# A change to a kernel

A Trainium2 kernel in raw Bass. Each change is traced through the code before it is run; then its result is given, and at the end why.

## The inputs

From the reference program:

~~~python
D_MODEL = 1024
BATCH = 1
SEQ = 256
DEPTH = 2
CHUNK = 64
PLE_DIM = 256
EPS = 1e-6
N_EVEN = (DEPTH + 1) // 2
N_ODD = DEPTH // 2
MIX_WIDTH = D_MODEL
A_HEADS = 8
A_HEAD_DIM = MIX_WIDTH // 2 // A_HEADS
A_WIDTH = A_HEADS * A_HEAD_DIM
GMLP_BLOCK = 128
B_WIDTH = MIX_WIDTH - A_WIDTH
CONV_W = 3
AB_IN = 2 * A_WIDTH + 3 * B_WIDTH
C_HEAD_DIM = 128
C_HEADS = D_MODEL // C_HEAD_DIM
C_WIDTH = C_HEADS * C_HEAD_DIM
D_FF = ((8 * D_MODEL // 3 + 127) // 128) * 128
N_EXPERTS = 8
TOP_K = 2
E_FF = 7 * D_MODEL // 2
kernel_name = "hybrid_gmlp_shortconv_hgrn2_moe_trunk"
_drawn_inputs = setup_inputs
def setup_inputs(seed: int = 0) -> dict:
    key = jax.random.key(seed)
    ks = iter(jax.random.split(key, 32))
    f32 = jnp.float32
    def nrm(shape, scale):
        return jax.random.normal(next(ks), shape, f32) * scale
    return {
        "x": nrm((BATCH, SEQ, D_MODEL), 1.0),
        "p": nrm((DEPTH, BATCH, SEQ, PLE_DIM), 1.0),
        "norm_g": 1.0 + nrm((DEPTH, 4, D_MODEL), 0.1),
        "w_in_ab": nrm((N_EVEN, D_MODEL, AB_IN), D_MODEL ** -0.5),
        "a_ln_g": 1.0 + nrm((N_EVEN, A_WIDTH), 0.1),
        "a_ln_b": nrm((N_EVEN, A_WIDTH), 0.1),
        "a_ws": nrm((N_EVEN, A_HEADS, GMLP_BLOCK, GMLP_BLOCK), GMLP_BLOCK ** -0.5),
        "a_bs": 1.0 + nrm((N_EVEN, A_HEADS, GMLP_BLOCK), 0.1),
        "b_conv": nrm((N_EVEN, CONV_W, B_WIDTH), CONV_W ** -0.5),
        "w_out_ab": nrm((N_EVEN, MIX_WIDTH, D_MODEL), MIX_WIDTH ** -0.5),
        "ffn_w_gu": nrm((N_EVEN, D_MODEL, 2 * D_FF), D_MODEL ** -0.5),
        "ffn_w_down": nrm((N_EVEN, D_FF, D_MODEL), D_FF ** -0.5),
        "w_in_c": nrm((N_ODD, D_MODEL, 4 * C_WIDTH), D_MODEL ** -0.5),
        "lb_param": nrm((DEPTH, C_WIDTH), 0.5),
        "c_onorm_g": 1.0 + nrm((N_ODD, C_WIDTH), 0.1),
        "w_out_c": nrm((N_ODD, C_WIDTH, D_MODEL), C_WIDTH ** -0.5),
        "w_router": nrm((N_ODD, D_MODEL, N_EXPERTS), D_MODEL ** -0.5),
        "b_router": nrm((N_ODD, N_EXPERTS), 0.01),
        "e_w_gu": nrm((N_ODD, N_EXPERTS, D_MODEL, 2 * E_FF), D_MODEL ** -0.5),
        "e_w_down": nrm((N_ODD, N_EXPERTS, E_FF, D_MODEL), E_FF ** -0.5),
        "ple_w_proj": nrm((DEPTH, PLE_DIM, D_MODEL), PLE_DIM ** -0.5),
        "ple_w_gate": nrm((DEPTH, D_MODEL, D_MODEL), D_MODEL ** -0.5),
    }
def setup_inputs(seed=0):
    import zlib
    import numpy as np
    out = dict(_drawn_inputs(seed))
    spreads = {}
    factors = {}
    for name, (base, spread) in spreads.items():
        noise = np.random.default_rng([zlib.crc32(name.encode()), seed]).standard_normal(out[name].shape)
        drawn = base * np.exp(spread * noise) if base else spread * noise
        out[name] = __import__('jax').numpy.asarray(drawn.astype(out[name].dtype))
    for name, factor in factors.items():
        out[name] = (out[name] * factor).astype(out[name].dtype)
    return out
~~~

## The kernel

This version passes the check below. Parts that the changes do not touch are left out, as marked.

~~~python
from contextlib import ExitStack
import concourse.bass as bass
from concourse import mybir
ALU = mybir.AluOpType
ACT = mybir.ActivationFunctionType
AXX = mybir.AxisListType.X
F32 = mybir.dt.float32
F32R = mybir.dt.float32r
BF16 = mybir.dt.bfloat16
I32 = mybir.dt.int32
U8 = mybir.dt.uint8
P = 128
RING = 6
RAW = 3
GW = 2048
HW = GW // 2
N = 512
EPS = 1e-6
V_N00, V_N02, V_N10, V_N12, V_LB0, V_LB1, V_ABS, V_CONV, V_ROWS = 0, 8, 16, 24, 32, 40, 48, 56, 68
def trunk(nc, x_d, p_d, norm_g, w_in_ab, a_ln_g, a_ln_b, a_ws, a_bs, b_conv, w_out_ab, ffn_w_gu,
          ffn_w_down, w_in_c, lb_param, c_onorm_g, w_out_c, w_router, b_router, e_w_gu, e_w_down,
          ple_w_proj, ple_w_gate, out_d):
    _, SEQ, D = x_d.shape
    T = SEQ // P
    KT = D // P
    HK = KT // 2
    FF = ffn_w_down.shape[1]
    FB = FF // 256
    E = e_w_down.shape[1]
    EF = e_w_down.shape[2]
    EU = EF // N
    ITEM = 6 * EU
    XTRA = T * P * 2 // (P + 1)
    ITEMS = E + XTRA
    HEADS, HD = 8, 128
    AH, AD = a_ws.shape[1], a_ln_g.shape[1] // a_ws.shape[1]
    AW = AH * AD
    G_AB = 0
    G_OUT = G_AB + 2 * 5
    G_FFN = G_OUT + 4
    G_PLE0 = G_FFN + 3 * FB
    G_INC = G_PLE0 + 5
    G_OUTC = G_INC + 16
    G_MOE = G_OUTC + 4
    assert G_MOE % RING == 0 and ITEM % RING == 0 and G_MOE % RAW == 0
    with ExitStack() as ctx:
        def sb(name, shape, dt=F32):
            return ctx.enter_context(nc.sbuf_tensor(name, shape, dt))
        def sem(name):
            return ctx.enter_context(nc.semaphore(name))
        raw = sb("raw", [P, RAW, GW])
        w_hi = sb("w_hi", [P, RING, GW], F32R)
        w_lo = sb("w_lo", [P, RING, GW], F32R)
        x = sb("x", [P, T, D])
        xn = sb("xn", [P, T, D])
        xT_hi = sb("xT_hi", [P, KT, SEQ], F32R)
        xT_lo = sb("xT_lo", [P, KT, SEQ], F32R)
        gain = sb("gain", [P, D])
        hT_hi = sb("hT_hi", [P, N], F32R)
        hT_lo = sb("hT_lo", [P, N], F32R)
        SC = sb("SC", [P, 9 * 1024 + 8])
        ident = sb("ident", [P, P])
        ones = sb("ones", [P, P])
        before = sb("before", [P, P])
# ... lines 65 to 67 left out
        junk = sb("junk", [P, T * D], BF16)
        vcol = sb("vcol", [P, V_ROWS])
# ... lines 70 to 72 left out
        ss = sb("ss", [P, 8])
        nr = sb("nr", [P, 3, 16])
        lbc = sb("lbc", [P, 4, HEADS])
        rt = sb("rt", [P, 384])
# ... lines 77 to 80 left out
        PS = ctx.enter_context(nc.psum_tensor("PS", [P, 8, N], F32))
        def area(k, n=1):
            return SC[:, 1024 * k:1024 * (k + n)]
# ... lines 84 to 95 left out
        conv = area(6).rearrange("p (k s) -> p k s", k=HK)
# ... lines 97 to 102 stand in the diff
        pgate = area(6, 2)
# ... lines 104 to 112 left out
        oo = area(0, 2).rearrange("p (t n) -> p t n", t=T)
        osq = area(2, 2)
        gg = xn
# ... lines 116 to 137 stand in the diff
        gate_act = sem("gate_act")
        f_evac, q_evac, i_evac, g_evac = (
            sem("f_evac"), sem("q_evac"), sem("i_evac"), sem("g_evac"))
# ... lines 141 to 143 left out
        o_done, o_sq, o_ready = sem("o_done"), sem("o_sq"), sem("o_ready")
# ... lines 145 to 154 left out
        def _(sp):
            def load(g, src, turns=0):
                for s in range(2):
                    part = slice(s * HW, (s + 1) * HW)
                    if g >= RAW:
# ... lines 160 to 166 stand in the diff
                    load(g, w_in_ab[2 * c + h])
# ... lines 168 to 233 left out
        def _(pool):
            count = [0]
            def step(ins):
                count[0] += 1
                ins.then_inc(pool_step, 1)
                pool.wait_ge(pool_step, count[0])
# ... lines 240 to 260 left out
            for n, v in enumerate(gains):
# ... lines 262 to 266 left out
                if n == 4:
                    pool.dma_start(pn[:, :, :], p_d[1, 0].rearrange("(t p) n -> p t n", p=P)).then_inc(p_full, 16)
        @block.tensor
        def _(pe):
            def split_matmul(out, a_hi, a_lo, b_hi, b_lo, start, stop):
# ... lines 272 to 295 stand in the diff
            pe.wait_ge(ws_full, 16)
# ... lines 297 to 307 stand in the diff
            for k in range(HK):
# ... lines 309 to 329 left out
            for k in range(HK):
                for t in range(T):
                    c = (k % 2) * SEQ + t * P
                    m = pe.transpose(PS[:, 2 + k // 2, c:c + P], ya[:, t, k * P:(k + 1) * P], ident[:, :])
# ... lines 334 to 343 stand in the diff
            def ffn_gu(g, turns=0):
                half_granule(g, 0, 0, True, False, turns)
                half_granule(g + 1, 0, 1, False, True, turns)
            def ffn_turn(n):
                pe.wait_ge(h_ready, n)
                hv = hh.rearrange("p (t q r) -> p t r q", t=T, r=2)
                for r in range(2):
                    for t in range(T):
# ... lines 352 to 358 stand in the diff
                    for c in range(2):
# ... lines 360 to 380 stand in the diff
                    pe.wait_ge(acc_done, last_item * T + 3 * T)
                for kk in range(2):
                    for t in range(T):
                        c = (kk * T + t) * P
                        m = pe.transpose(PS[:, 3, c:c + P], pn[:, t, kk::2], ident[:, :])
                m.then_inc(pT_psum, 1)
                pe.wait_ge(pT_ready, layer + 1)
                for kk in range(2):
                    pe.wait_ge(lo_done, turns * 2 * RING + (2 * g + kk + 1))
                    for c in range(2):
                        for t in range(T):
                            a = slice((kk * T + t) * P, (kk * T + t + 1) * P)
                            w = slice(kk * D + c * N, kk * D + (c + 1) * N)
# ... lines 394 to 408 stand in the diff
                    pe.wait_ge(*evac)
                half_granule(G_INC + n, c % 2, h, h == 0, h == 1)
# ... lines 411 to 417 left out
            def level(n):
                pe.wait_ge(qk_ready, n + 1)
                for hd in range(HEADS):
                    for t in range(T):
                        tok = slice(t * P, (t + 1) * P)
                        c = (hd % 2) * SEQ + t * P
# ... lines 424 to 431 stand in the diff
            turn_heads(f_nat, fT_psum)
# ... lines 433 to 460 left out
            for t in range(T):
                for hd in range(HEADS):
                    o = PS[:, 2 * t + hd // 4, (hd % 4) * P:(hd % 4 + 1) * P]
                    m = pe.matmul(o, attn[:, hd, t, :], iv[:, t, hd * HD:(hd + 1) * HD], start=True, stop=(t == 0),
                                  skip_group_check=True)
# ... lines 466 to 483 stand in the diff
                                     wr_hi[:, k, :], wr_lo[:, k, :], k == 0, k == KT - 1)
# ... lines 485 to 573 left out
            last_item = pe.value_load(itab[0:1, 0:1], min_val=E - 1, max_val=ITEMS - 1)
# ... lines 575 to 578 left out
            item(last_item, True)
# ... lines 580 to 586 stand in the diff
                for s in range(2):
                    part = slice(s * HW, (s + 1) * HW)
                    if g >= RING:
                        act.wait_ge(used, turns * 2 * RING + (2 * (g - RING) + s + 1))
                    act.wait_ge(raw_full[g % RAW][s], turns * (16 * RING // RAW) + 16 * (g // RAW + 1))
                    act.activation(w_hi[:, g % RING, part], raw[:, g % RAW, part], ACT.Copy).then_inc(hi_done, 1)
            def product(g, turns=0):
                act.wait_ge(used, turns * 2 * RING + 2 * g)
# ... lines 595 to 633 stand in the diff
            product(G_AB + 2)
# ... lines 635 to 642 left out
            act.activation(cT[:, :, 2:SEQ + 2], PS[:, 2:4, :].rearrange("p b (k s) -> p (b k) s", k=2),
                           ACT.Copy).then_inc(cT_ready, 1)
# ... lines 645 to 662 stand in the diff
            def hT(n):
                act.wait_ge(hT_psum, n)
                act.activation(hT_hi[:, :], PS[:, 2, :], ACT.Copy).then_inc(hT_act, 1)
# ... lines 666 to 669 left out
            with act.Fori(0, (FB - 1) // 2) as it:
                for j in range(2):
                    hi(21 + 3 * j, it)
                    hi(22 + 3 * j, it)
                    product(G_FFN + 4 + 3 * j, it)
# ... lines 675 to 701 stand in the diff
            his(59, 61)
            product(G_INC + 4)
            act.activation(f_nat[:, :, N:D], PS[:, 2:4, :], ACT.Copy).then_inc(f_evac, 1)
# ... lines 705 to 727 left out
            act.activation(gg[:, :, 0:N], PS[:, 0:2, :], ACT.Silu).then_inc(g_evac, 1)
            his(70, 72)
# ... lines 730 to 745 stand in the diff
                act.wait_ge(gat_done, n * 2)
                for k in range(KT):
                    m = act.activation(xT_hi[:, k, 0:P], PS[:, 6 + k // 4, (k % 4) * P:(k % 4 + 1) * P], ACT.Copy,
                                       scale=vcol[:, V_N12 + k:V_N12 + k + 1])
# ... lines 750 to 789 left out
            with act.Fori(0, last_item) as i:
                item(i, False)
# ... lines 792 to 802 stand in the diff
            def step(ins):
                count[0] += 1
                ins.then_inc(dve_step, 1)
                dve.wait_ge(dve_step, count[0])
            def lo(g, turns=0):
                for s in range(2):
                    part = slice(s * HW, (s + 1) * HW)
                    dve.wait_ge(hi_done, turns * 2 * RING + (2 * g + s + 1))
                    dve.tensor_tensor(w_lo[:, g % RING, part], raw[:, g % RAW, part], w_hi[:, g % RING, part].bitcast(F32),
                                      ALU.subtract).then_inc(lo_done, 1)
# ... lines 813 to 869 stand in the diff
            l0, l1 = vcol[:, V_LB0:V_LB0 + 8], vcol[:, V_LB1:V_LB1 + 8]
# ... lines 871 to 873 left out
            dve.sem_inc(exp_ask, 1)
            dve.wait_ge(s_wr, 1)
            dve.tensor_tensor(wr_lo[:, :, :], wr[:, :, :], wr_hi[:, :, :].bitcast(F32), ALU.subtract).then_inc(s_wr, 1)
# ... lines 877 to 884 stand in the diff
            step(dve.tensor_tensor(xr_, ii, ir, ALU.bitwise_xor))
# ... lines 886 to 911 left out
            dve.wait_ge(used, 2 * (G_AB + 6))
            dve.tensor_tensor(xb, PS[:, 4:6, :], xb, ALU.mult).then_inc(c_ready, 1)
# ... lines 914 to 920 stand in the diff
            step(dve.tensor_tensor(vc, vc, lng.unsqueeze(1).broadcast_to([P, T, AW]), ALU.mult))
            dve.tensor_tensor(vc, vc, lnb.unsqueeze(1).broadcast_to([P, T, AW]), ALU.add).then_inc(vn_ready, 1)
# ... lines 923 to 925 left out
            for tap in range(3):
                for k in range(HK):
                    w = vcol[:, V_CONV + tap * HK + k:V_CONV + tap * HK + k + 1]
                    src = cT[:, k, tap:tap + SEQ]
                    if tap == 0:
                        m = dve.tensor_scalar(conv[:, k, :], src, w, None, ALU.mult)
                    else:
                        m = dve.scalar_tensor_tensor(out=conv[:, k, :], in0=src, scalar=w, in1=conv[:, k, :],
                                                     op0=ALU.mult, op1=ALU.add)
# ... lines 935 to 941 stand in the diff
                cols = slice(h * AD, (h + 1) * AD)
# ... lines 943 to 957 stand in the diff
                dve.tensor_tensor(hh.rearrange("p (t n) -> p t n", t=T), sg.rearrange("p (t n) -> p t n", t=T),
# ... lines 959 to 971 left out
            def pT(n):
# ... lines 973 to 995 stand in the diff
                m = dve.tensor_scalar(fT[:, hd, :], fT[:, hd, :], lbc[:, 1, hd:hd + 1], lbc[:, 0, hd:hd + 1],
# ... lines 997 to 1035 left out
            dve.sem_inc(qk_ready, 1)
            dve.wait_ge(g_evac, 2)
            dve.wait_ge(gain_full, 48)
# ... lines 1039 to 1058 stand in the diff
            pair = rt[:, 128:128 + E * E].rearrange("p (a b) -> p a b", a=E)
# ... lines 1060 to 1187 left out
            item(last_item, True)
# ... lines 1189 to 1198 stand in the diff
def granules(w, sides=1, columns=512):
# ... lines 1200 to 1228 left out
~~~

## The check

Each version is built for the chip and then run in the instruction-level simulator with its race detector on. The run must end, and the outputs must be finite and agree with the reference within bounds. A version can fail by a data race, a semaphore race, a deadlock, NaN or inf, wrong values, a read of memory that it has not written, or a refusal by the build. The simulator fills memory that was never written with NaN and refuses most reads of bytes that still belong to an earlier tile. The race detector takes semaphore waits and drains, with what follows from them, as order. Queue order serves between TensorE's matmuls and transposes, except in the row-tile case below; on another engine it does not order a compute instruction's write after an earlier compute instruction's read, whatever the distance. It also counts as data races, when nothing orders them, two engines on one PSUM bank and 32-partition quadrant, reads included; two matmuls from different row tiles of one tiling mode into one bank and quadrant; and two Pool instructions in which different Q7 cores both read or both write the same 16 partitions, the cores being counted from each operand's start partition. A wait on an engine's compute instruction covers its earlier compute instructions. Most reads of SBUF or PSUM bytes last written under another tensor's name are refused, padding included.

## Change 1, to the kernel above

~~~diff
--- before.py
+++ after.py
@@ -97,6 +97,7 @@
         ybT = area(7).rearrange("p (k s) -> p k s", k=HK)
         uu = xn[:, 0, :].rearrange("p (t n) -> p t n", t=T)
         ya = xn[:, 1, :].rearrange("p (t n) -> p t n", t=T)
+        yg = (area(5).rearrange("p (c n) -> p c n", c=2), area(8).rearrange("p (c n) -> p c n", c=2))
         sg = SC[:, 3 * 1024:3 * 1024 + N]
         hh = SC[:, 3 * 1024 + N:4 * 1024]
         pn = SC[:, 4 * 1024 + 512:5 * 1024].rearrange("p (t n) -> p t n", t=T)
@@ -116,22 +117,25 @@
         acc = area(0, 2).rearrange("p (t n) -> p t n", t=T)
         ye_hi, ye_lo = xT_hi[:, :, P:2 * P], xT_lo[:, :, P:2 * P]
         sel = SC[:, 4 * 1024:4 * 1024 + T * P].rearrange("p (t c) -> p t c", t=T)
+        x_full = [sem(f"x_full{t}") for t in range(T)]
         raw_full = [(sem(f"raw_full{i}a"), sem(f"raw_full{i}b")) for i in range(RAW)]
         hi_done, lo_done, used = sem("hi_done"), sem("lo_done"), sem("used")
         gain_full, gain_free = sem("gain_full"), sem("gain_free")
-        x_full, small_full, ws_full, ln_full, p_full = (
-            sem("x_full"), sem("small_full"), sem("ws_full"), sem("ln_full"), sem("p_full"))
+        small_full, ws_full, ln_full, p_full = (
+            sem("small_full"), sem("ws_full"), sem("ln_full"), sem("p_full"))
         consts, seg_in = sem("consts"), sem("seg_in")
         s_vT, s_vcol, s_wsT, s_wsE, s_wr = sem("vrow_turned"), sem("vcol_ready"), sem("ws_turned"), sem("wsT_ready"), sem("wr_split")
         xT_psum, xT_act, xT_ready = sem("xT_psum"), sem("xT_act"), sem("xT_ready")
         xn_ready = sem("xn_ready")
         ss_ready, rstd_ready = sem("ss_ready"), sem("rstd_ready")
+        y_squared, weighed = sem("y_squared"), sem("weighed")
         x_ready = sem("x_ready")
         v_gelu, vn_ready, xb_ready, c_ready, bg_ready, u_ready = (
             sem("v_gelu"), sem("vn_ready"), sem("xb_ready"), sem("c_ready"), sem("bg_ready"), sem("u_ready"))
         cT_psum, cT_ready, bgT_psum, yb_ready, gm_done, ya_ready = (
             sem("cT_psum"), sem("cT_ready"), sem("bgT_psum"), sem("yb_ready"), sem("gm_done"), sem("ya_ready"))
-        yT_psum, ybT_hi = sem("yT_psum"), sem("ybT_hi")
+        yT_psum, ybT_ready, yb_act, ya_act, yaT_ready = sem("yT_psum"), sem("ybT_ready"), sem("yb_act"), sem("ya_act"), sem("yaT_ready")
+        y_tile0 = sem("y_tile0")
         silu_done, h_ready, cur_step = sem("silu_done"), sem("h_ready"), sem("cur_step")
         hT_psum, hT_act, hT_ready = sem("hT_psum"), sem("hT_act"), sem("hT_ready")
         pT_psum, pT_act, pT_ready = sem("pT_psum"), sem("pT_act"), sem("pT_ready")
@@ -160,7 +164,7 @@
                         sp.wait_ge(lo_done, turns * 2 * RING + (2 * (g - RAW) + s + 1))
                     sp.dma_start(raw[:, g % RAW, part], src[:, part]).then_inc(raw_full[g % RAW][s], 16)
             for t in range(T):
-                sp.dma_start(x[:, t, :], x_d[0, t * P:(t + 1) * P, :]).then_inc(x_full, 16)
+                sp.dma_start(x[:, t, :], x_d[0, t * P:(t + 1) * P, :]).then_inc(x_full[t], 16)
             g = G_AB
             for c in (1, 2, 3, 4, 0):
                 for h in range(2):
@@ -272,24 +276,52 @@
                 pe.matmul(out, a_hi, b_hi, start=start, stop=False, skip_group_check=True)
                 pe.matmul(out, a_lo, b_hi, start=False, stop=False, skip_group_check=True)
                 return pe.matmul(out, a_hi, b_lo, start=False, stop=stop, skip_group_check=True)
+            banks_of = ((0, 1), (2, 3), (4, 5), (6, 7), (4, 6), (5, 7))
+            OUT = 4
+            def part(g, s, t, pair, h, first, last):
+                for j in (2 * s, 2 * s + 1):
+                    r = slice(j * N, (j + 1) * N)
+                    tok = slice(t * P, (t + 1) * P)
+                    m = split_matmul(PS[:, banks_of[pair][t], :], xT_hi[:, HK * h + j, tok], xT_lo[:, HK * h + j, tok],
+                                     w_hi[:, g % RING, r], w_lo[:, g % RING, r],
+                                     first and j == 0, last and j == HK - 1)
+                return m
             def half_granule(g, pair, h, first, last, turns=0):
                 for s in range(2):
                     pe.wait_ge(lo_done, turns * 2 * RING + (2 * g + s + 1))
-                    for t, j in ((t, j) for t in range(T) for j in (2 * s, 2 * s + 1)):
-                        r = slice(j * N, (j + 1) * N)
-                        tok = slice(t * P, (t + 1) * P)
-                        m = split_matmul(PS[:, 2 * pair + t, :], xT_hi[:, HK * h + j, tok], xT_lo[:, HK * h + j, tok],
-                                         w_hi[:, g % RING, r], w_lo[:, g % RING, r],
-                                         first and j == 0, last and j == HK - 1)
+                    for t in range(T):
+                        m = part(g, s, t, pair, h, first, last)
                     m.then_inc(used, 1)
-            def turn_x(src):
-                for b in range(4):
-                    for j in range(2):
-                        kt = 2 * b + j
-                        for t in range(T):
-                            c = (j * T + t) * P
-                            m = pe.transpose(PS[:, 4 + b, c:c + P], src[:, t, kt * P:(kt + 1) * P], ident[:, :])
+            def tile_by_tile(granules, ready, turns=0):
+                for t in range(T):
+                    pe.wait_ge(xT_ready, ready + t + 1)
+                    for g, pair, h, first, last in granules:
+                        for s in range(2):
+                            if t == 0:
+                                pe.wait_ge(lo_done, turns * 2 * RING + (2 * g + s + 1))
+                            m = part(g, s, t, pair, h, first, last)
+                            if t == T - 1:
+                                m.then_inc(used, 1)
+            def last_granule(g, pair, h, turns=0):
+                pe.wait_ge(lo_done, turns * 2 * RING + (2 * g + 2))
+                for t in range(T):
+                    for s in range(2):
+                        m = part(g, s, t, pair, h, False, True)
+                        if t == T - 1:
+                            m.then_inc(used, 1)
+                    if t == 0:
+                        m.then_inc(y_tile0, 1)
+            def turn_x(src, t):
+                for b in range(2):
+                    for j in range(HK):
+                        kt = HK * b + j
+                        m = pe.transpose(PS[:, 4 + 2 * t + b, j * P:(j + 1) * P], src[:, t, kt * P:(kt + 1) * P],
+                                         ident[:, :])
                     m.then_inc(xT_psum, 1)
+            def turn_xn(n):
+                for t in range(T):
+                    pe.wait_ge(xn_ready, T * n + t + 1)
+                    turn_x(xn, t)
             pe.wait_ge(consts, 1)
             pe.wait_ge(small_full, 160)
             pe.transpose(PS[:, 0, 0:V_ROWS], vrow, ident[0:V_ROWS, 0:V_ROWS]).then_inc(s_vT, 1)
@@ -297,11 +329,10 @@
             for h in range(AH):
                 m = pe.transpose(PS[:, 1 + h // 4, (h % 4) * P:(h % 4 + 1) * P], ws[:, h, :], ident[:, :])
             m.then_inc(s_wsT, 1)
-            pe.wait_ge(xn_ready, 1)
-            turn_x(xn)
-            pe.wait_ge(xT_ready, 1)
+            turn_xn(0)
             pe.wait_ge(s_wsE, 1)
-            for n in range(4):
+            tile_by_tile([(G_AB + k, k // 2, k % 2, k % 2 == 0, k % 2 == 1) for k in range(4)], 0)
+            for n in range(2, 4):
                 for h in range(2):
                     half_granule(G_AB + 2 * n + h, n, h, h == 0, h == 1)
             pe.wait_ge(c_ready, 1)
@@ -334,10 +365,10 @@
             m.then_inc(yT_psum, 1)
             pe.wait_ge(yb_ready, 1)
             for c in range(2):
-                half_granule(G_OUT + c, 2 + c, 1, True, False)
-            pe.wait_ge(xT_ready, 2)
-            for c in range(2):
-                half_granule(G_OUT + 2 + c, 2 + c, 0, False, True)
+                half_granule(G_OUT + c, OUT + c, 1, True, False)
+            pe.wait_ge(yaT_ready, 1)
+            half_granule(G_OUT + 2, OUT, 0, False, True)
+            last_granule(G_OUT + 3, OUT + 1, 0)
             def clear(banks):
                 for b in banks:
                     pe.matmul(PS[:, b, :], zeros[:, 0:P], zeros[:, :], start=True, stop=False, skip_group_check=True)
@@ -352,7 +383,7 @@
                         c = (r * T + t) * P
                         m = pe.transpose(PS[:, 2, c:c + P], hv[:, t, r, :], ident[:, :])
                 m.then_inc(hT_psum, 1)
-            def ffn_down(g, n, last, turns=0):
+            def ffn_down(g, n, turns=0):
                 pe.wait_ge(hT_ready, n)
                 for r in range(2):
                     pe.wait_ge(lo_done, turns * 2 * RING + (2 * g + r + 1))
@@ -360,21 +391,33 @@
                         for t in range(T):
                             a = slice((r * T + t) * P, (r * T + t + 1) * P)
                             w = slice(r * D + c * N, r * D + (c + 1) * N)
-                            m = split_matmul(PS[:, 4 + 2 * c + t, :], hT_hi[:, a], hT_lo[:, a],
-                                             w_hi[:, g % RING, w], w_lo[:, g % RING, w], False, last and r == 1)
+                            m = split_matmul(PS[:, 4 + 2 * t + c, :], hT_hi[:, a], hT_lo[:, a],
+                                             w_hi[:, g % RING, w], w_lo[:, g % RING, w], False, False)
                     m.then_inc(used, 1)
-            pe.wait_ge(xn_ready, 2)
-            turn_x(xn)
-            pe.wait_ge(xT_ready, 3)
-            ffn_gu(G_FFN)
+            def ffn_last(g, n):
+                pe.wait_ge(hT_ready, n)
+                pe.wait_ge(lo_done, 2 * g + 2)
+                for t in range(T):
+                    for r in range(2):
+                        for c in range(2):
+                            a = slice((r * T + t) * P, (r * T + t + 1) * P)
+                            w = slice(r * D + c * N, r * D + (c + 1) * N)
+                            m = split_matmul(PS[:, 4 + 2 * t + c, :], hT_hi[:, a], hT_lo[:, a],
+                                             w_hi[:, g % RING, w], w_lo[:, g % RING, w], False, r == 1)
+                        if t == T - 1:
+                            m.then_inc(used, 1)
+                    if t == 0:
+                        m.then_inc(y_tile0, 1)
+            turn_xn(1)
+            tile_by_tile([(G_FFN, 0, 0, True, False), (G_FFN + 1, 0, 1, False, True)], T)
             clear(range(4, 8))
             ffn_turn(1)
             with pe.Fori(0, (FB - 1) // 2) as it:
                 for j in range(2):
                     ffn_gu(G_FFN + 2 + 3 * j, it)
-                    ffn_down(G_FFN + 4 + 3 * j, 2 * it + (j + 1), False, it)
+                    ffn_down(G_FFN + 4 + 3 * j, 2 * it + (j + 1), it)
                     ffn_turn(2 * it + (j + 2))
-            ffn_down(G_PLE0 - 1, FB, True)
+            ffn_last(G_PLE0 - 1, FB)
             def ple(layer, g, turned, turns=0):
                 pe.wait_ge(p_full, 16 * (layer + 1))
                 if layer == 1:
@@ -394,15 +437,14 @@
                             m = split_matmul(PS[:, 2 * c + t, :], hT_hi[:, a], hT_lo[:, a],
                                              w_hi[:, g % RING, w], w_lo[:, g % RING, w], kk == 0, kk == 1)
                     m.then_inc(used, 1)
-                pe.wait_ge(x_ready, turned)
-                turn_x(x)
-                pe.wait_ge(xT_ready, 4 if layer == 0 else 8)
-                for j in range(4):
-                    half_granule(g + 1 + j, 2 + j // 2, j % 2, j % 2 == 0, j % 2 == 1, turns)
-            ple(0, G_PLE0, 2 * T)
-            pe.wait_ge(xn_ready, 3)
-            turn_x(xn)
-            pe.wait_ge(xT_ready, 5)
+                for t in range(T):
+                    pe.wait_ge(x_ready, turned + t + 1)
+                    turn_x(x, t)
+                tile_by_tile([(g + 1 + j, OUT + j // 2, j % 2, j % 2 == 0, j % 2 == 1) for j in range(3)],
+                             (2 if layer == 0 else 6) * T, turns)
+                last_granule(g + 4, OUT + 1, 1, turns)
+            ple(0, G_PLE0, T)
+            turn_xn(2)
             def proj(n, evac=None):
                 c, h = n // 2, n % 2
                 if evac:
@@ -424,8 +466,7 @@
                         m = pe.matmul(PS[:, 4 + hd // 2, c:c + P], kT[:, hd, tok], qT[:, hd, tok],
                                       start=True, stop=True, skip_group_check=True)
                 m.then_inc(at_done, 1)
-            for n in range(4):
-                proj(n)
+            tile_by_tile([(G_INC + n, n // 2, n % 2, n % 2 == 0, n % 2 == 1) for n in range(4)], 3 * T)
             proj(4, (f_evac, 1))
             proj(5)
             pe.wait_ge(f_evac, 2)
@@ -466,18 +507,16 @@
                     if t == 1:
                         m = pe.matmul(o, attx[:, hd, :], iv[:, 0, hd * HD:(hd + 1) * HD], start=False, stop=True,
                                       skip_group_check=True)
-            m.then_inc(o_done, 1)
-            pe.wait_ge(o_ready, 1)
-            turn_x(oo)
-            pe.wait_ge(xT_ready, 6)
-            for c in range(2):
-                for h in range(2):
-                    half_granule(G_OUTC + 2 * c + h, 2 + c, h, h == 0, h == 1)
-            pe.wait_ge(xn_ready, 4)
-            turn_x(xn)
-            pe.wait_ge(xT_ready, 7)
+                m.then_inc(o_done, 1)
+            for t in range(T):
+                pe.wait_ge(o_ready, t + 1)
+                turn_x(oo, t)
+            tile_by_tile([(G_OUTC + n, OUT + n // 2, n % 2, n % 2 == 0, n % 2 == 1) for n in range(3)], 4 * T)
+            last_granule(G_OUTC + 3, OUT + 1, 1)
+            turn_xn(3)
             pe.wait_ge(s_wr, 2)
             for t in range(T):
+                pe.wait_ge(xT_ready, 5 * T + t + 1)
                 for k in range(KT):
                     tok = slice(t * P, (t + 1) * P)
                     m = split_matmul(PS[:, 0, t * E:(t + 1) * E], xT_hi[:, k, tok], xT_lo[:, k, tok],
@@ -580,7 +619,7 @@
             pe.wait_ge(ye_ready, last_item + 2)
             pe.wait_ge(selT_ready, last_item + 2)
             scatter()
-            ple(1, G_MOE, 5 * T, last_item * EU + EU)
+            ple(1, G_MOE, 4 * T, last_item * EU + EU)
         @block.scalar
         def _(act):
             def hi(g, turns=0):
@@ -595,39 +634,52 @@
             def his(a, b):
                 for g in range(a, b):
                     hi(g)
-            def xT(n, v, base):
-                for b in range(4):
-                    act.wait_ge(xT_psum, 4 * base + b + 1)
-                    for j in range(2):
-                        kt = 2 * b + j
-                        src = PS[:, 4 + b, j * SEQ:(j + 1) * SEQ]
-                        m = act.activation(xT_hi[:, kt, :], src, ACT.Copy,
+            def xT(t, n, v):
+                for b in range(2):
+                    act.wait_ge(xT_psum, 2 * T * n + 2 * t + b + 1)
+                    for j in range(HK):
+                        kt, src = HK * b + j, PS[:, 4 + 2 * t + b, j * P:(j + 1) * P]
+                        m = act.activation(xT_hi[:, kt, t * P:(t + 1) * P], src, ACT.Copy,
                                            scale=1.0 if v is None else vcol[:, v + kt:v + kt + 1])
                     m.then_inc(xT_act, 1)
-            def square_y(src):
+            def square_y(k, t, src):
                 for c in range(2):
-                    for t in range(T):
-                        m = act.activation(junk[:, (2 * c + t) * N:(2 * c + t + 1) * N], src(c, t), ACT.Square,
-                                           accum_out=ss[:, 2 * c + t:2 * c + t + 1])
-                m.then_inc(ss_ready, 1)
-            def square_x():
-                for t in range(T):
-                    m = act.activation(junk[:, t * D:(t + 1) * D], x[:, t, :], ACT.Square, accum_out=ss[:, 4 + t:5 + t])
-                m.then_inc(ss_ready, 1)
-            def scale_x(n):
-                act.wait_ge(rstd_ready, n)
-                for t in range(T):
-                    m = act.activation(xn[:, t, :], x[:, t, :], ACT.Copy, scale=nr[:, 1, t:t + 1])
-                m.then_inc(xn_ready, 1)
-            in_psum = lambda c, t: PS[:, 4 + 2 * c + t, :]
-            act.wait_ge(x_full, 16 * T)
-            square_x()
+                    if c == 1:
+                        act.wait_ge(weighed, 2 * T * k + 2 * t + 1)
+                    act.activation(junk[:, t * D + c * N:t * D + (c + 1) * N], src(t)[:, c, :], ACT.Square,
+                                   accum_out=ss[:, 2 * c + t:2 * c + t + 1]).then_inc(y_squared, 1)
+            def square_x(t):
+                act.activation(junk[:, t * D:(t + 1) * D], x[:, t, :], ACT.Square,
+                               accum_out=ss[:, 4 + t:5 + t]).then_inc(ss_ready, 1)
+            def scale_x(t, n):
+                act.wait_ge(rstd_ready, T * n + t + 1)
+                act.activation(xn[:, t, :], x[:, t, :], ACT.Copy, scale=nr[:, 1, t:t + 1]).then_inc(xn_ready, 1)
+            in_psum = lambda t: PS[:, 4 + 2 * t:6 + 2 * t, :]
+            def norms(k, y_n, g, x_n, n, v, turned):
+                act.wait_ge(y_tile0, y_n)
+                square_y(k, 0, in_psum)
+                product(g)
+                square_y(k, 1, in_psum)
+                act.wait_ge(x_ready, x_n + 1)
+                square_x(0)
+                scale_x(0, n)
+                act.wait_ge(x_ready, x_n + 2)
+                square_x(1)
+                xT(0, turned, v)
+                scale_x(1, n)
+                xT(1, turned, v)
+            for t in range(T):
+                act.wait_ge(x_full[t], 16)
+                square_x(t)
             act.wait_ge(small_full, 160)
             act.activation(wr_hi[:, :, :], wr[:, :, :], ACT.Copy).then_inc(s_wr, 1)
-            scale_x(1)
-            his(0, 3)
+            for t in range(T):
+                scale_x(t, 0)
+            his(0, 2)
             act.wait_ge(s_vcol, 1)
-            xT(0, V_N00, 0)
+            xT(0, 0, V_N00)
+            xT(1, 0, V_N00)
+            his(2, 3)
             act.wait_ge(exp_ask, 1)
             act.activation(lbc[:, 0:2, :], lbc[:, 2:4, :], ACT.Exp).then_inc(exp_done, 1)
             his(3, 7)
@@ -645,18 +697,13 @@
             his(12, 14)
             product(G_AB + 10)
             act.activation(uu, PS[:, 0:2, :], ACT.Gelu_apprx_tanh).then_inc(u_ready, 1)
-            act.wait_ge(ybT_hi, 1)
-            act.activation(xT_hi[:, HK:KT, :], ybT, ACT.Copy).then_inc(xT_act, 1)
+            act.wait_ge(ybT_ready, 1)
+            act.activation(xT_hi[:, HK:KT, :], ybT, ACT.Copy).then_inc(yb_act, 1)
             act.wait_ge(yT_psum, 1)
             act.activation(xT_hi[:, 0:HK, :], PS[:, 2:4, :].rearrange("p b (k s) -> p (b k) s", k=2),
-                           ACT.Copy).then_inc(xT_act, 1)
+                           ACT.Copy).then_inc(ya_act, 1)
             his(14, 18)
-            product(G_FFN)
-            square_y(in_psum)
-            act.wait_ge(x_ready, T)
-            square_x()
-            scale_x(3)
-            xT(1, V_N02, 1)
+            norms(0, 1, G_FFN, 0, 1, V_N02, 1)
             his(18, 20)
             def silu():
                 act.activation(sg.rearrange("p (t n) -> p t n", t=T), PS[:, 0:2, 0:256], ACT.Silu).then_inc(silu_done, 1)
@@ -675,27 +722,40 @@
                     silu()
                     hi(23 + 3 * j, it)
                     hT(2 * it + (j + 2))
+            act.wait_ge(y_tile0, 2)
+            square_y(1, 0, in_psum)
             product(G_PLE0)
-            square_y(in_psum)
+            square_y(1, 1, in_psum)
             def pT(n):
                 act.wait_ge(pT_psum, n)
                 act.activation(hT_hi[:, :], PS[:, 3, :], ACT.Copy).then_inc(pT_act, 1)
-            def gate(g, turns=0):
-                for c in range(2):
-                    product(g + 3 + 2 * c, turns)
-                    act.activation(pgate[:, c * 1024:(c + 1) * 1024], PS[:, 4 + 2 * c:6 + 2 * c, :].rearrange("p b n -> p (b n)"),
+            def gate(g, y_n, turns=0):
+                product(g + 3, turns)
+                for t in range(T):
+                    m = act.activation(pgate[:, t * N:(t + 1) * N], PS[:, 4 + 2 * t, :], ACT.Sigmoid)
+                m.then_inc(gate_act, 1)
+                for t in range(T):
+                    if t == 0:
+                        act.wait_ge(y_tile0, y_n)
+                    else:
+                        product(g + 5, turns)
+                    act.activation(pgate[:, 1024 + t * N:1024 + (t + 1) * N], PS[:, 5 + 2 * t, :],
                                    ACT.Sigmoid).then_inc(gate_act, 1)
             pT(1)
             his(51, 52)
-            act.wait_ge(x_ready, 2 * T)
-            xT(2, None, 2)
+            xT(0, 2, None)
+            xT(1, 2, None)
             his(52, 54)
             hi(54)
-            gate(G_PLE0)
+            gate(G_PLE0, 3)
+            act.wait_ge(x_ready, 2 * T + 1)
+            square_x(0)
+            scale_x(0, 2)
             act.wait_ge(x_ready, 3 * T)
-            square_x()
-            scale_x(5)
-            xT(3, V_N10, 3)
+            square_x(1)
+            xT(0, 3, V_N10)
+            scale_x(1, 2)
+            xT(1, 3, V_N10)
             his(55, 59)
             product(G_INC + 2)
             act.activation(f_nat[:, :, 0:N], PS[:, 0:2, :], ACT.Copy).then_inc(f_evac, 1)
@@ -730,16 +790,14 @@
             product(G_INC + 16)
             act.activation(gg[:, :, N:D], PS[:, 2:4, :], ACT.Silu).then_inc(g_evac, 1)
             his(72, 74)
-            act.wait_ge(o_done, 1)
-            act.activation(osq, PS[:, 0:4, :].rearrange("p b n -> p (b n)"), ACT.Square).then_inc(o_sq, 1)
-            xT(4, None, 4)
+            for t in range(T):
+                act.wait_ge(o_done, t + 1)
+                act.activation(osq[:, t * D:(t + 1) * D], PS[:, 2 * t:2 * t + 2, :].rearrange("p b n -> p (b n)"),
+                               ACT.Square).then_inc(o_sq, 1)
+            xT(0, 4, None)
+            xT(1, 4, None)
             his(74, 76)
-            product(G_MOE)
-            square_y(in_psum)
-            act.wait_ge(x_ready, 4 * T)
-            square_x()
-            scale_x(7)
-            xT(5, V_N12, 5)
+            norms(2, 4, G_MOE, 3 * T, 3, V_N12, 5)
             act.wait_ge(lg_max, 1)
             act.activation(rt[:, 2 * E:4 * E], rt[:, 4 * E:6 * E], ACT.Exp).then_inc(lg_exp, 1)
             def xg(n):
@@ -792,11 +850,12 @@
             item(last_item, True)
             output(G_MOE, last_item * EU + EU)
             act.wait_ge(acc_done, last_item * T + 3 * T)
-            square_y(lambda c, t: acc[:, t, c * N:(c + 1) * N])
+            for t in range(T):
+                square_y(3, t, lambda t: acc[:, t, :].rearrange("p (c n) -> p c n", c=2))
             pT(2)
-            act.wait_ge(x_ready, 5 * T)
-            xT(7, None, 6)
-            gate(G_MOE, last_item * EU + EU)
+            xT(0, 6, None)
+            xT(1, 6, None)
+            gate(G_MOE, 5, last_item * EU + EU)
         @block.vector
         def _(dve):
             count = [0]
@@ -813,57 +872,67 @@
             def los(a, b):
                 for g in range(a, b):
                     lo(g)
-            def rsqrt(n):
-                v, y, a = (nr[:, k, 0:n] for k in range(3))
+            def rsqrt(c0, c1):
+                v, y, a = (nr[:, k, c0:c1] for k in range(3))
                 step(dve.tensor_single_scalar(a.bitcast(I32), v.bitcast(I32), 1, op=ALU.logical_shift_right))
                 step(dve.tensor_scalar(y.bitcast(I32), a.bitcast(I32), -1.0, float(0x5F3759DF), ALU.mult, ALU.add))
                 for _ in range(3):
                     step(dve.tensor_tensor(a, y, y, ALU.mult))
                     step(dve.scalar_tensor_tensor(out=a, in0=a, scalar=-0.5, in1=v, op0=ALU.mult, op1=ALU.mult))
                     step(dve.scalar_tensor_tensor(out=y, in0=a, scalar=1.5, in1=y, op0=ALU.add, op1=ALU.mult))
-            def norm_x(n):
-                dve.wait_ge(ss_ready, n)
-                step(dve.tensor_scalar(nr[:, 0, 0:T], ss[:, 4:4 + T], 1.0 / D, EPS, ALU.mult, ALU.add))
-                rsqrt(T)
+            def norm_x(n, t):
+                dve.wait_ge(ss_ready, T * n + t + 1)
+                step(dve.tensor_scalar(nr[:, 0, t:t + 1], ss[:, 4 + t:5 + t], 1.0 / D, EPS, ALU.mult, ALU.add))
+                rsqrt(t, t + 1)
                 dve.sem_inc(rstd_ready, 1)
-            def norm_y(n, gains, src, xr):
-                dve.wait_ge(ss_ready, n)
-                step(dve.tensor_tensor(nr[:, 2, 0:T], ss[:, 0:T], ss[:, T:2 * T], ALU.add))
-                step(dve.tensor_scalar(nr[:, 0, 0:T], nr[:, 2, 0:T], 1.0 / D, EPS, ALU.mult, ALU.add))
-                rsqrt(T)
-                dve.sem_inc(rstd_ready, 1)
+            def weigh_y(k, t, gains, src):
                 dve.wait_ge(gain_full, 16 * gains)
-                for t in range(T):
-                    for c in range(2):
-                        cols = slice(c * N, (c + 1) * N)
-                        y = src(c, t)
-                        tmp = SC[:, 5 * 1024 + c * N:5 * 1024 + (c + 1) * N]
-                        m = dve.scalar_tensor_tensor(out=tmp, in0=y, scalar=nr[:, 1, t:t + 1], in1=gain[:, cols],
-                                                     op0=ALU.mult, op1=ALU.mult)
-                        step(m)
-                        if t == T - 1 and c == 1 and gains < 5:
-                            dve.sem_inc(gain_free, 1)
-                        m = dve.tensor_tensor(x[:, t, cols], x[:, t, cols], tmp, ALU.add)
-                        if c == 0:
-                            step(m)
-                    m.then_inc(x_ready, 1)
-                    dve.wait_ge(x_ready, xr - T + t + 1)
-            def xT(n, v, base):
-                for b in range(4):
-                    dve.wait_ge(xT_act, base + b + 1)
-                    for j in range(2):
-                        kt = 2 * b + j
-                        src = PS[:, 4 + b, j * SEQ:(j + 1) * SEQ]
-                        up = xT_hi[:, kt, :].bitcast(F32)
+                for c in (1, 0):
+                    if c == 0:
+                        dve.wait_ge(y_squared, 2 * T * k + 2 * t + 1)
+                    dve.tensor_tensor(yg[t][:, c, :], src(t)[:, c, :], gain[:, c * N:(c + 1) * N], ALU.mult).then_inc(weighed, 1)
+                dve.wait_ge(weighed, 2 * T * k + 2 * t + 2)
+                if t == T - 1 and gains < 5:
+                    dve.sem_inc(gain_free, 1)
+            def stats_y(k, t):
+                dve.wait_ge(y_squared, 2 * T * k + 2 * t + 2)
+                step(dve.tensor_tensor(nr[:, 2, t:t + 1], ss[:, t:t + 1], ss[:, T + t:T + t + 1], ALU.add))
+                step(dve.tensor_scalar(nr[:, 0, t:t + 1], nr[:, 2, t:t + 1], 1.0 / D, EPS, ALU.mult, ALU.add))
+                rsqrt(t, t + 1)
+            def add_y(t, xr):
+                xt = x[:, t, :].rearrange("p (c n) -> p c n", c=2)
+                dve.scalar_tensor_tensor(out=xt, in0=yg[t], scalar=nr[:, 1, t:t + 1], in1=xt, op0=ALU.mult,
+                                         op1=ALU.add).then_inc(x_ready, 1)
+                dve.wait_ge(x_ready, xr + t + 1)
+            def xT(t, n, v):
+                for b in range(2):
+                    dve.wait_ge(xT_act, 2 * T * n + 2 * t + b + 1)
+                    for j in range(HK):
+                        kt, src = HK * b + j, PS[:, 4 + 2 * t + b, j * P:(j + 1) * P]
+                        dst, up = xT_lo[:, kt, t * P:(t + 1) * P], xT_hi[:, kt, t * P:(t + 1) * P].bitcast(F32)
                         if v is None:
-                            m = dve.tensor_tensor(xT_lo[:, kt, :], src, up, ALU.subtract)
+                            m = dve.tensor_tensor(dst, src, up, ALU.subtract)
                         else:
-                            m = dve.scalar_tensor_tensor(out=xT_lo[:, kt, :], in0=src, scalar=vcol[:, v + kt:v + kt + 1],
+                            m = dve.scalar_tensor_tensor(out=dst, in0=src, scalar=vcol[:, v + kt:v + kt + 1],
                                                          in1=up, op0=ALU.mult, op1=ALU.subtract)
                 m.then_inc(xT_ready, 1)
-            in_psum = lambda c, t: PS[:, 4 + 2 * c + t, :]
+            in_psum = lambda t: PS[:, 4 + 2 * t:6 + 2 * t, :]
+            def norms(k, y_n, g, gains, n, xr, v, turned):
+                dve.wait_ge(y_tile0, y_n)
+                weigh_y(k, 0, gains, in_psum)
+                stats_y(k, 0)
+                add_y(0, xr)
+                dve.wait_ge(used, 2 * g)
+                weigh_y(k, 1, gains, in_psum)
+                norm_x(n, 0)
+                stats_y(k, 1)
+                add_y(1, xr)
+                xT(0, turned, v)
+                norm_x(n, 1)
+                xT(1, turned, v)
             dve.memset(cT[:, :, 0:2], 0.0)
-            norm_x(1)
+            norm_x(0, 0)
+            norm_x(0, 1)
             dve.wait_ge(s_vT, 1)
             step(dve.tensor_copy(vcol[:, :], PS[:, 0, 0:V_ROWS]))
             dve.sem_inc(s_vcol, 1)
@@ -877,8 +946,10 @@
             dve.wait_ge(s_wsT, 1)
             step(dve.tensor_copy(wsT, PS[:, 1:3, :].rearrange("p b (h i) -> p (b h) i", h=4)))
             dve.memset(wsT[64:P, :, 0:64], 0.0).then_inc(s_wsE, 1)
-            los(0, 3)
-            xT(1, V_N00, 0)
+            los(0, 2)
+            xT(0, 0, V_N00)
+            xT(1, 0, V_N00)
+            lo(2)
             dve.wait_ge(seg_in, 2)
             ii, ir, cmp = iota_c[:, :].bitcast(I32), rt[:, 0:P].bitcast(I32), rt[:, P:2 * P]
             xr_ = rt[:, 2 * P:3 * P].bitcast(I32)
@@ -914,7 +985,7 @@
             step(dve.tensor_tensor(qh, ch, ch, ALU.mult))
             step(dve.tensor_reduce(m2, qh, AXX, ALU.add))
             step(dve.tensor_scalar(nr[:, 0, 0:AG], m2, 1.0 / AD, EPS, ALU.mult, ALU.add))
-            rsqrt(AG)
+            rsqrt(0, AG)
             lo(9)
             step(dve.tensor_tensor(ch, ch, nr[:, 1, 0:AG].unsqueeze(2).broadcast_to([P, AG, AD]), ALU.mult))
             dve.wait_ge(ln_full, 32)
@@ -935,7 +1006,7 @@
                 step(m)
             dve.wait_ge(bgT_psum, 1)
             step(dve.tensor_tensor(ybT, conv, PS[:, 4:6, :].rearrange("p b (k s) -> p (b k) s", k=2), ALU.mult))
-            dve.sem_inc(ybT_hi, 1)
+            dve.sem_inc(ybT_ready, 1)
             dve.wait_ge(u_ready, 1)
             for h in range(AH):
                 src = PS[:, 6 + h // 4, (h % 4) * P:(h % 4 + 1) * P].rearrange("p (t d) -> p t d", t=T)
@@ -943,15 +1014,13 @@
                 m = dve.scalar_tensor_tensor(out=ya[:, :, cols], in0=src, scalar=vcol[:, V_ABS + h:V_ABS + h + 1],
                                              in1=uu[:, :, cols], op0=ALU.add, op1=ALU.mult)
             m.then_inc(ya_ready, 1)
-            dve.wait_ge(xT_act, 5)
+            dve.wait_ge(yb_act, 1)
             dve.tensor_tensor(xT_lo[:, HK:KT, :], ybT, xT_hi[:, HK:KT, :].bitcast(F32), ALU.subtract).then_inc(yb_ready, 1)
-            dve.wait_ge(xT_act, 6)
+            dve.wait_ge(ya_act, 1)
             dve.tensor_tensor(xT_lo[:, 0:HK, :], PS[:, 2:4, :].rearrange("p b (k s) -> p (b k) s", k=2),
-                              xT_hi[:, 0:HK, :].bitcast(F32), ALU.subtract).then_inc(xT_ready, 1)
+                              xT_hi[:, 0:HK, :].bitcast(F32), ALU.subtract).then_inc(yaT_ready, 1)
             los(12, 18)
-            norm_y(2, 1, in_psum, T)
-            norm_x(3)
-            xT(3, V_N02, 6)
+            norms(0, 1, G_FFN, 1, 1, 0, V_N02, 1)
             los(18, 21)
             def hidden(n):
                 dve.wait_ge(silu_done, n)
@@ -973,23 +1042,34 @@
                 dve.wait_ge(pT_act, n)
                 dve.tensor_tensor(hT_lo[:, :], PS[:, 3, :], hT_hi[:, :].bitcast(F32), ALU.subtract).then_inc(pT_ready, 1)
             def embed(n, xr):
-                for c in range(2):
-                    dve.wait_ge(gate_act, 2 * n + c + 1)
-                    g = pgate[:, c * 1024:(c + 1) * 1024]
-                    step(dve.tensor_tensor(g, g, PS[:, 2 * c:2 * c + 2, :].rearrange("p b n -> p (b n)"), ALU.mult))
-                    for t in range(T):
-                        cols = slice(c * N, (c + 1) * N)
-                        m = dve.tensor_tensor(x[:, t, cols], x[:, t, cols], g[:, t * N:(t + 1) * N], ALU.add)
-                    m.then_inc(x_ready, 1)
-                dve.wait_ge(x_ready, xr)
-            norm_y(4, 2, in_psum, 2 * T)
+                dve.wait_ge(gate_act, 3 * n + 1)
+                g = pgate[:, 0:1024]
+                step(dve.tensor_tensor(g, g, PS[:, 0:2, :].rearrange("p b n -> p (b n)"), ALU.mult))
+                step(dve.tensor_tensor(x[:, :, 0:N], x[:, :, 0:N], g.rearrange("p (t n) -> p t n", t=T), ALU.add))
+                for t in range(T):
+                    g = pgate[:, 1024 + t * N:1024 + (t + 1) * N]
+                    dve.wait_ge(gate_act, 3 * n + 2 + t)
+                    step(dve.tensor_tensor(g, g, PS[:, 2 + t, :], ALU.mult))
+                    dve.tensor_tensor(x[:, t, N:D], x[:, t, N:D], g, ALU.add).then_inc(x_ready, 1)
+                dve.wait_ge(x_ready, xr + T)
+            dve.wait_ge(y_tile0, 2)
+            weigh_y(1, 0, 2, in_psum)
+            stats_y(1, 0)
+            dve.wait_ge(used, 2 * G_PLE0)
+            weigh_y(1, 1, 2, in_psum)
+            add_y(0, T)
             pT(1)
+            stats_y(1, 1)
+            add_y(1, T)
             los(51, 52)
-            xT(4, None, 10)
+            xT(0, 2, None)
+            xT(1, 2, None)
             los(52, 55)
-            embed(0, 3 * T)
-            norm_x(5)
-            xT(5, V_N10, 14)
+            embed(0, 2 * T)
+            norm_x(2, 0)
+            norm_x(2, 1)
+            xT(0, 3, V_N10)
+            xT(1, 3, V_N10)
             los(55, 62)
             for hd in range(HEADS):
                 dve.wait_ge(fT_act, hd // 2 + 1)
@@ -1039,20 +1119,21 @@
             step(dve.tensor_tensor(gg[:, :, :], gg[:, :, :], gain[:, :].unsqueeze(1).broadcast_to([P, T, D]), ALU.mult))
             dve.sem_inc(gain_free, 1)
             los(72, 74)
-            dve.wait_ge(o_sq, 1)
-            OG = T * HEADS
-            step(dve.tensor_reduce(rt[:, 0:OG], osq.rearrange("p (g n) -> p g n", n=HD), AXX, ALU.add))
-            step(dve.tensor_scalar(nr[:, 0, 0:OG], rt[:, 0:OG], 1.0 / HD, EPS, ALU.mult, ALU.add))
-            rsqrt(OG)
-            step(dve.tensor_tensor(oo.rearrange("p t (h n) -> p (t h) n", n=HD),
-                                   PS[:, 0:4, :].rearrange("p b (h n) -> p (b h) n", n=HD),
-                                   nr[:, 1, 0:OG].unsqueeze(2).broadcast_to([P, OG, HD]), ALU.mult))
-            dve.tensor_tensor(oo, oo, gg[:, :, :], ALU.mult).then_inc(o_ready, 1)
-            xT(6, None, 18)
+            for t in range(T):
+                dve.wait_ge(o_sq, t + 1)
+                heads = slice(t * HEADS, (t + 1) * HEADS)
+                ot = oo[:, t, :].rearrange("p (h n) -> p h n", n=HD)
+                step(dve.tensor_reduce(rt[:, heads], osq[:, t * D:(t + 1) * D].rearrange("p (g n) -> p g n", n=HD), AXX,
+                                       ALU.add))
+                step(dve.tensor_scalar(nr[:, 0, heads], rt[:, heads], 1.0 / HD, EPS, ALU.mult, ALU.add))
+                rsqrt(t * HEADS, (t + 1) * HEADS)
+                step(dve.tensor_tensor(ot, PS[:, 2 * t:2 * t + 2, :].rearrange("p b (h n) -> p (b h) n", n=HD),
+                                       nr[:, 1, heads].unsqueeze(2).broadcast_to([P, HEADS, HD]), ALU.mult))
+                dve.tensor_tensor(oo[:, t, :], oo[:, t, :], gg[:, t, :], ALU.mult).then_inc(o_ready, 1)
+            xT(0, 4, None)
+            xT(1, 4, None)
             los(74, 76)
-            norm_y(6, 4, in_psum, 4 * T)
-            norm_x(7)
-            xT(7, V_N12, 22)
+            norms(2, 4, G_MOE, 4, 3, 3 * T, V_N12, 5)
             chosen, ex, lm, lg = (rt[:, k * T * E:(k + 1) * T * E] for k in range(4))
             mx, rank = rt[:, 64:64 + T], rt[:, 80:80 + T * E]
             later = rt[:, 256:256 + E * E].rearrange("p (a b) -> p a b", a=E)
@@ -1189,10 +1270,14 @@
             output(last_item + 2)
             add_output(last_item + 1, last_item * 2 + 3)
             dve.wait_ge(acc_done, last_item * T + 3 * T)
-            norm_y(8, 5, lambda c, t: acc[:, t, c * N:(c + 1) * N], 5 * T)
             pT(2)
-            xT(8, None, 26)
-            embed(1, 6 * T)
+            for t in range(T):
+                weigh_y(3, t, 5, lambda t: acc[:, t, :].rearrange("p (c n) -> p c n", c=2))
+                stats_y(3, t)
+                add_y(t, 4 * T)
+            xT(0, 6, None)
+            xT(1, 6, None)
+            embed(1, 5 * T)
 _INS = ["x", "p", "norm_g", "w_in_ab", "a_ln_g", "a_ln_b", "a_ws", "a_bs", "b_conv", "w_out_ab", "ffn_w_gu",
         "ffn_w_down", "w_in_c", "lb_param", "c_onorm_g", "w_out_c", "w_router", "b_router", "e_w_gu", "e_w_down",
         "ple_w_proj", "ple_w_gate"]
~~~

### Trace

1. The hunks in order.
 - Views: adds `yg` over SC areas 5 and 8.
 - Semaphores: `x_full` per tile; adds `y_squared`, `weighed`, `yb_act`, `ya_act`, `yaT_ready`, `y_tile0`; renames `ybT_hi`.
 - SP: x loads go to `x_full[t]`.
 - TensorE: `part`, `tile_by_tile`, `last_granule`, per-tile `turn_x` into banks 4+2t and 5+2t, `ffn_last`, pairs 4 and 5 = banks (4,6), (5,7), per-tile `o_done`.
 - ScalarE: `xT`, `square_y`, `square_x`, `scale_x` and `norms` per tile; `gate` gives three increments; `osq` per tile; the tail squares `acc` before `pT(2)`.
 - VectorE: `rsqrt(c0, c1)`, `weigh_y`, `stats_y`, `add_y`, `norms`, `embed`, `oo` per tile; the tail runs `pT(2)` before `weigh_y`.

2. `x_ready` counts. `add_y` gives 1,2 (xr=0), then 3,4 (xr=T), `embed(0, 2 * T)` gives 5,6, `norms` 2 gives 7,8, the tail 9,10, `embed(1, 5 * T)` 11,12. `ple(0, G_PLE0, T)` waits 3,4; `ple(1, G_MOE, 4 * T, ...)` waits 9,10; ScalarE waits 1,2, then 5,6, then 7,8. All agree.

3. Turn counts. Seven turns, four `xT_psum`/`xT_act` and two `xT_ready` each. `tile_by_tile` bases 0, T, 2T, 3T, 4T, the router 5T, the last 6T match turns 0 to 6. The two former `xT_act` increments for ya and yb moved to `ya_act` and `yb_act`, so 2T·n has no offset. `rstd_ready`, `ss_ready` and `xn_ready` are T·n+t+1 for n=0..3. They agree.

4. Can `tile_by_tile` starve the ring? Its first call needs lo of 0..3 before any `used`. `his(3,7)` includes hi(6), whose raw slot 6%3=0 is loaded only after lo(3); in the old order this also preceded `product(G_AB + 2)`, so lo(3) could not wait on that product. For granules 48..50, `his(52,54)` needs `used` of 46 and 47, and hi(54) needs 48, released in the t=1 trip after lo(50). For 52..55, VectorE starts `los(55, 62)` after its turns, and hi(55) needs only `used` of 49. The ring closes.

5. Bank conflicts around `y_tile0`. Pair 4 puts tile 0 in bank 4 and tile 1 in bank 6; pair 5 puts them in 5 and 7. After tile 0, TensorE writes 6 and 7 only by `last_granule` or `ffn_last`. ScalarE squares bank 4 first while VectorE weighs bank 5; then ScalarE's c=1 waits `weighed` 2Tk+2t+1 and VectorE's c=0 waits `y_squared` 2Tk+2t+1. The PSUM page of the Trainium skill says reads against reads collide in one bank and quadrant; this handshake keeps the two readers apart. `turn_xn(1)` for t=0 needs `scale_x(0, 1)`, which needs `add_y(0)`, which comes after both readers of banks 4 and 5. It holds.

6. `gate`: `product(g + 3)` covers pair 4, so banks 4 and 6 are read while TensorE is on 5 or 7. Bank 5 is read after `y_tile0`, bank 7 after `product(g + 5)`. `gate_act` values 3n+1, 3n+2, 3n+3 match `embed`. `y_tile0` values 1 to 5 match OUT, FFN, PLE0, OUTC, PLE1.

7. SBUF reuse. `nr` columns t are rewritten only after `x_ready` or a later ScalarE increment; `junk` tile t is rewritten by `square_x` after `x_ready` has covered the squares of `square_y`, and by `square_y` after `rstd_ready` has covered those of `square_x`. `osq` tile 0 is now written while the t=1 head matmuls read `attn`, `attx` and `iv`; their areas are in left-out lines, as are other users of area 8, so nothing is concluded from them. `weigh_y` and `add_y` each end with a wait, so the next writer of `yg[t]` is ordered behind its reader on VectorE.

8. Does the handshake cycle inside `norms`? ScalarE: square c=0 tile 0, wait `weighed`, c=1, `product(g)`, tile 1, then `x_ready`. VectorE: weigh c=1 tile 0, wait `y_squared`, c=0, stats, `add_y(0)`, wait `used`, weigh tile 1, then `norm_x(n, 0)`. Each wait of one of these two engines on the other is met by an instruction earlier in the other queue. The layer 0 FFN has the same shape: ScalarE runs both `square_y(1, t)` and then `pT(1)`; VectorE runs both `weigh_y(1, t)` before its `pT(1)`. No cycle.

9. The tail is ordered differently. On ScalarE after `acc_done`: `square_y(3, t, ...)` for t=0,1, and only then `pT(2)`. On VectorE after `acc_done`: `pT(2)`, and only then `weigh_y(3, t, 5, ...)`. Is that a cycle?
 - ScalarE, t=0: c=0 posts `y_squared` 13. For c=1 it runs `act.wait_ge(weighed, 2 * T * k + 2 * t + 1)` with k=3: `weighed` ≥ 13.
 - `weighed` so far: k=0,1,2 with four increments each, so 12. The thirteenth comes from VectorE's `weigh_y(3, 0, ...)`, c=1.
 - VectorE is before that in `pT(2)`: `dve.wait_ge(pT_act, n)` with n=2. `pT_act` is 1 after layer 0. Its second increment is `act.activation(hT_hi[:, :], PS[:, 3, :], ACT.Copy).then_inc(pT_act, 1)` in ScalarE's `pT(2)`, behind the two `square_y` calls.
 - So ScalarE waits for `weighed` 13 and VectorE for `pT_act` 2, each posted only by the other, later in its queue.

10. Could another engine break it? In the printed lines `weighed` is incremented only in `weigh_y` and `pT_act` only in ScalarE's `pT`. TensorE posts `pT_psum` and then waits `pT_ready` 2, which VectorE posts after its blocked wait, so TensorE stops too. Both engines process waits in program order, so no schedule avoids it. The old `norm_y` also preceded `pT(2)` on VectorE; its replacement was placed after it, while the new `weighed` wait made ScalarE depend on it.

11. Forecast: the printed lines before the tail show no race or refusal, and the layer 0 handshake is sound. In the last norm the run stops on every schedule, with `weighed` at 12 and `pT_act` at 1. The aliasing in step 7 is only possible, while this hang is certain.

Verdict before the run: it deadlocks (chance of passing: 3 in 100).

### Result

The version deadlocked.

~~~text
DeadlockException: Deadlock detected!
simulate(): machine quiescent with 20 timeline(s) still parked — deadlock:
  core 0 I-1136: parked on SemWait { wait: SyncWait { sync_type: semaphore, id: 132, ant_name: Some("x_ready"), wait_mode: sem_ge_imm, wait_value: Some(12), wait_reg: None }, receive_overhead_ns: 0 }
  core 0 I-4895: parked on SemWait { wait: SyncWait { sync_type: semaphore, id: 131, ant_name: Some("weighed"), wait_mode: sem_ge_imm, wait_value: Some(13), wait_reg: None }, receive_overhead_ns: 8 }
  core 0 I-6653: parked on SemWait { wait: SyncWait { sync_type: semaphore, id: 158, ant_name: Some("pT_act"), wait_mode: sem_ge_imm, wait_value: Some(2), wait_reg: None }, receive_overhead_ns: 7 }
[cut]
~~~

## Trying a fix

Step 9 found this: `weighed` parked at 13 is ScalarE in `square_y(3, 0, ...)`, and `pT_act` parked at 2 is VectorE in `pT(2)`. `x_ready` at 12 only follows. ScalarE must run `pT(2)` before its squares, which keeps VectorE's new order.

~~~diff
--- before.py
+++ after.py
@@ -851,7 +851,7 @@
             output(G_MOE, last_item * EU + EU)
             act.wait_ge(acc_done, last_item * T + 3 * T)
+            pT(2)
             for t in range(T):
                 square_y(3, t, lambda t: acc[:, t, :].rearrange("p (c n) -> p c n", c=2))
-            pT(2)
             xT(0, 6, None)
             xT(1, 6, None)
~~~

ScalarE's `pT(2)` needs only `pT_psum` 2, which TensorE posts before waiting for `pT_ready`. VectorE's `pT(2)` then passes and both engines enter the handshake. The `hT_hi` write stays behind TensorE's earlier reads through `pT_psum`, and no count moves. The tail's `gate` values 4 to 6 and `x_ready` up to 12 agree. The remaining risk is a fault the stop hid, such as an aliasing of `yg` or `osq` in left-out lines. Chance of passing: 88 in 100.

The patched version passed the check.

The run confirms that the stop is gone and that no fault behind it shows in the check; the patched version was not run on a chip. The patch cures the fault and keeps every part of the change. It gives up squaring `acc` ahead of ScalarE's `pT(2)`. "ScalarE must run `pT(2)` before its squares" is too strong: VectorE's `pT(2)` could instead stand behind its tail loop.

## Why change 1 failed

The rule is from the code: two in-order queues stop for good when each waits for an increment that stands later in the other. Before the change, `square_y` did not wait on VectorE, so once `acc_done` was met ScalarE reached its `pT(2)` without a further wait on VectorE, and `norm_y(8, ...)` stood ahead of VectorE's.

A chip would hang as well (not run): the Trainium skill's page on debugging hangs names unsatisfiable semaphore waits as a cause.

The trace in hindsight. The trace's forecast was right, and step 9 decided it. Step 7 left the `attn`, `attx` and `iv` areas and the other users of area 8 open because their lines are left out. Step 4 rests partly on left-out lines too, since VectorE's `lo(3)` is not printed. The patched version leaves the lines behind these doubts untouched and passed, so the check finds no fault there; this says nothing certain about a chip.

To carry over. When a change adds a handshake in which two engines wait on each other inside a helper, compare the order of every call to it against the other exchanges between those engines, in both queues; here one norm of four had its handshake on opposite sides of `pT(2)`.
